# A change to a kernel

A Trainium2 kernel in Tile. Each change is traced through the code before it is run; then its result is given, and at the end why.

## The inputs

From the reference program:

~~~python
D_MODEL = 1024
BATCH = 1
SEQ = 256
DEPTH = 1
GRID_W = 64
CTX_LEN = 256
RMS_EPS = 1e-6
D_MIX = 2 * D_MODEL
HEAD_DIM = 64
SSD_WIDTH = D_MIX // 2
SSD_HEADS = SSD_WIDTH // HEAD_DIM
SSD_GROUPS = 4
SSD_HPG = SSD_HEADS // SSD_GROUPS
SSD_STATE = 128
SSD_CONV = 5
SSD_CHUNK = 128
SSD_CONV_DIM = SSD_WIDTH + 2 * SSD_GROUPS * SSD_STATE
HY_WIDTH = D_MIX - SSD_WIDTH
HY_HEADS = HY_WIDTH // HEAD_DIM
HY_ORDER = 2
HY_SHORT = 3
HY_EMB = 33
HY_BANDS = (HY_EMB - 1) // 2
HY_HIDDEN = 64
HY_TARGET = 1e-2
HY_FAST_DECAY = 0.3
HY_SLOW_DECAY = 1.5
HY_MAX_DECAY = math.log(HY_TARGET) / HY_FAST_DECAY
HY_MIN_DECAY = math.log(HY_TARGET) / HY_SLOW_DECAY
PEER_HEADS = 8
PEER_KEYS = 128
PEER_EXPERTS = PEER_KEYS * PEER_KEYS
PEER_TOPK = 16
PEER_DKEY = 256
PEER_BLOCK = 128
OFF_XBC = SSD_WIDTH
OFF_DT = OFF_XBC + SSD_CONV_DIM
OFF_HY = OFF_DT + 2 * SSD_HEADS
D_IN_PROJ = OFF_HY + (HY_ORDER + 1) * HY_WIDTH
DEPTH_2 = 2
CHUNK = 64
D_MIX_2 = D_MODEL
A_HEADS = 6
A_HEAD_DIM = 64
def setup_inputs(seed=0):
    out = dict(first_inputs(seed))
    for name, value in second_inputs(seed + 1).items():
        if name != "x":
            out[name + "_2"] = value
    return out
def setup_inputs(seed=0):
    import zlib
    import numpy as np
    out = dict(_drawn_inputs(seed))
    spreads = {}
    factors = {'ssd_d': 3.331,
     'ssd_norm': 3.019,
     'a_w_up_2': 7.981,
     'a_ln_b_2': 3.832,
     'a_v_down_2': 4.089,
     'a_v_up_2': 4.314,
     'c_ln_g_2': 3.414,
     'c_ln_b_2': 12.549}
    for name, (base, spread) in spreads.items():
        noise = np.random.default_rng([zlib.crc32(name.encode()), seed]).standard_normal(out[name].shape)
        drawn = base * np.exp(spread * noise) if base else spread * noise
        out[name] = jnp.asarray(drawn.astype(out[name].dtype))
    for name, factor in factors.items():
        out[name] = (out[name] * factor).astype(out[name].dtype)
    return out
~~~

## The kernel

This version passes the check below. Parts that the changes do not touch are left out, as marked.

~~~python
from contextlib import ExitStack
import math
import numpy as np
import concourse.bass as bass
import concourse.tile as tile
from concourse import mybir
F32 = mybir.dt.float32
F32R = mybir.dt.float32r
U32 = mybir.dt.uint32
I32 = mybir.dt.int32
AF = mybir.ActivationFunctionType
ALU = mybir.AluOpType
AX = mybir.AxisListType
PSUM = bass.MemoryType.PSUM
P = 128
T = 256
D = 1024
# ... lines 18 to 20 left out
def _pad(a):
    a = np.asarray(a, np.float32)
    out = np.zeros((P, a.shape[1]), np.float32)
    out[: a.shape[0]] = a
    return out
class Pack:
    def __init__(self):
        self.parts, self.at, self.n = [], {}, 0
    def add(self, name, a):
        a = np.asarray(a, np.float32)
        self.at[name] = (self.n, a.shape[1])
        self.n += a.shape[1]
        self.parts.append(a)
    def array(self):
        return np.ascontiguousarray(np.concatenate(self.parts, axis=1))
# ... lines 36 to 38 left out
def constants():
# ... lines 40 to 42 left out
    tri = [np.eye(P), s <= t, s < t, s >= t, s > t, np.ones((P, P)),
           np.broadcast_to(s % 32 == 0, (P, P)), (s // 64) == (t // 64)]
    out["k_tri"] = np.concatenate([np.asarray(a, np.float32) for a in tri], axis=1)
    L = T
    m, f = np.arange(P)[:, None], np.arange(P)[None, :] + 0.5
    ang = [2 * np.pi * f * (2 * m + par) / (2 * L) for par in range(2)]
# ... lines 49 to 62 left out
TRI = {"id": 0, "le": 1, "lt": 2, "ge": 3, "gt": 4, "one": 5, "sel": 6, "b64": 7}
def pack_first(x):
    pk = Pack()
# ... lines 66 to 75 left out
    pk.add("dt_bias", _pad(x["ssd_dt_bias"][0].reshape(32, 1)))
    pk.add("w1", _pad(x["hy_w1"][0]))
    pk.add("w2", _pad(x["hy_w2"][0]))
    pk.add("b1", _pad(x["hy_b1"][0][:, None]))
    pk.add("b2", _pad(x["hy_b2"][0][:, None]))
    pk.add("freq", _pad(x["hy_sin_freq"][0].T))
    rw = Pack()
    row = lambda v: np.asarray(v, np.float32).reshape(1, -1)
    rw.add("a_log", row(x["ssd_a_log"][0]))
    rw.add("filt_bias", row(x["hy_filt_bias"][0]))
    rw.add("g1b", row(x["b_mod"][0][2048:3072]))
    rw.add("g2b", row(x["b_mod"][0][5120:6144]))
    rw.add("final_norm", row(x["final_norm"]))
    return pk, rw
def host_first(x):
# ... lines 91 to 93 left out
    out["w_mod"] = np.ascontiguousarray(
        x["w_mod"][0].reshape(4, 2, P, 12, 512).transpose(3, 0, 2, 1, 4)).reshape(12, 4, P, 1024)
    w = x["w_in"][0]
    out["w_in"] = _blocks(np.concatenate([w[:, :3072], w[:, 3104:]], axis=1)).reshape(48, P, 1024)
    out["w_dt"] = np.ascontiguousarray(w[:, 3072:3104].reshape(8, P, 32).transpose(1, 0, 2)).reshape(P, 256)
# ... lines 99 to 101 left out
def weave(*gens):
    due = [0.0] * len(gens)
    left = set(range(len(gens)))
    while left:
        for i, (g, rate) in enumerate(gens):
# ... lines 107 to 111 left out
def chain(*gens):
    for g in gens:
        yield from g
def blend(main, side, n_main, n_side):
    done = 0
    for i, _ in enumerate(main):
# ... lines 118 to 120 left out
    for _ in side:
# ... lines 122 to 130 left out
class K:
    def __init__(self, ctx, tc, ins, pk_at, rw_at, dbg=None):
        self.ctx, self.tc, self.nc, self.ins = ctx, tc, tc.nc, ins
        self.pk_at, self.rw_at = pk_at, rw_at
        self.dbg = dbg
        self.more, self.turn_f, self.turn_h = None, 0, 0
        pool = lambda **k: ctx.enter_context(tc.tile_pool(**k))
        self.const = pool(name="const", bufs=1)
# ... lines 139 to 141 left out
        nc = self.nc
        npk = ins["pk"].shape[1]
        self.pk_t = self.const.tile([P, npk], F32, name="pk_t")
        nc.sync.dma_start(self.pk_t, ins["pk"])
        self.tri_t = self.const.tile([P, 8 * P], F32, name="tri")
        nc.sync.dma_start(self.tri_t, ins["k_tri"])
        self.rows = self.const.tile([P, D], F32, name="rows")
# ... lines 149 to 155 stand in the diff
        return self.tri_t[:, i * P:(i + 1) * P]
    def pk(self, name, i=0, n=1, parts=P):
        o = self.pk_at[name][0] + i
        return self.pk_t[:parts, o:o + n]
    def row(self, name, i=0, n=None, parts=P):
        o, w = self.rw_at[name]
        n = w if n is None else n
        return self.ins["rw"][0:1, o + i:o + i + n].to_broadcast([parts, n])
    def next_gain(self):
        n = next(self.gains, None)
        if n is not None:
            self.nc.sync.dma_start(self.rows, self.row(n))
    def show(self, name, ap):
        if self.dbg is not None and name in self.dbg:
            self.nc.sync.dma_start(self.dbg[name], ap)
    def split(self, src, wh, wl):
        nc = self.nc
        nc.scalar.copy(wh, src)
        nc.vector.tensor_tensor(wl, src, wh.bitcast(F32), ALU.subtract)
# ... lines 175 to 207 left out
    def rows_product(self, po, blocks, first, last):
        for tb in range(2):
            ts_ = slice(tb * P, (tb + 1) * P)
            for i, (ah, al, wh, wl) in enumerate(blocks):
                for nh in range(2):
                    ns = slice(nh * 512, (nh + 1) * 512)
                    self.mm3(po[tb * 2 + nh], ah[:, ts_], al[:, ts_], wh[:, ns], wl[:, ns], first and i == 0, last and i == len(blocks) - 1)
    def rstd_small(self, out, ss, n, eps_imm=1e-6):
        nc = self.nc
        k = ss.shape[1]
        nc.vector.tensor_scalar(out, ss, 1.0 / n, eps_imm, ALU.mult, ALU.add)
        nc.gpsimd.tensor_tensor(out, out, self.mhalf[:, :k], ALU.pow)
    def rstd(self, pst, groups, n, heads=1, eps=1e-6, floor=None):
        nc = self.nc
        c, ng = groups[0][0].shape[0], len(groups)
        ones = self.tri("one")[:c, 0:1] if heads == 1 else self.tri("b64")[:, 0:P:64]
        m = ng * 2 * heads
        pss = pst([P, 4], "pss")
        for g, terms in enumerate(groups):
            for t in range(2):
                o = (g * 2 + t) * heads
                for i, v in enumerate(terms):
                    nc.tensor.matmul(pss[:, o:o + heads], v[:, t * P:(t + 1) * P], ones, start=i == 0, stop=i == len(terms) - 1)
        r = self.small.tile([P, 4], F32, name="r4", tag="r4", bufs=2)
        if floor is None:
            nc.vector.tensor_scalar(r[:, :m], pss[:, :m], 1.0 / n, eps, ALU.mult, ALU.add)
        else:
            nc.vector.tensor_scalar(r[:, :m], pss[:, :m], floor, None, ALU.max)
        nc.gpsimd.tensor_tensor(r[:, :m], r[:, :m], self.mhalf[:, :m], ALU.pow)
        out = pst([P, ng, T], "prs")
        w = c // heads
        for g in range(ng):
            for t in range(2):
                for h in range(heads):
                    o = (g * 2 + t) * heads + h
                    nc.tensor.matmul(out[h * w:(h + 1) * w, g, t * P:(t + 1) * P], r[:, o:o + 1].to_broadcast([P, w]), self.tri("id"),
                                     start=True, stop=True)
        return out[:c]
    def sin(self, out, a, tmp):
        nc = self.nc
        M = 12582912.0
        nc.vector.tensor_scalar(tmp, a, 1.0 / (2 * math.pi), M, ALU.mult, ALU.add)
        nc.vector.tensor_scalar(tmp, tmp, M, None, ALU.subtract)
        C1 = 6.28125
        C2 = float(np.float32(2 * math.pi - C1))
        C3 = 2 * math.pi - C1 - C2
        nc.vector.scalar_tensor_tensor(a, tmp, -C1, a, ALU.mult, ALU.add)
        nc.vector.scalar_tensor_tensor(a, tmp, -C2, a, ALU.mult, ALU.add)
        nc.vector.scalar_tensor_tensor(a, tmp, -C3, a, ALU.mult, ALU.add)
        nc.vector.tensor_scalar(a, a, 3.1415925, -3.1415925, ALU.min, ALU.max)
        nc.scalar.activation(out, a, AF.Sin)
def rms_rows(k, pool, x):
    nc = k.nc
    xn = pool.tile([P, D], F32, name="xn", tag="xn", bufs=2)
    ss = k.small.tile([P, 1], F32, name="ss", tag="ss", bufs=4)
    nc.scalar.activation(xn, x, AF.Square, accum_out=ss)
# ... lines 264 to 270 left out
        pt = pst([P, 4, P], "pt")
        for j in range(4):
            nc.tensor.transpose(pt[:, j, :], src[:, (b0 + j) * P:(b0 + j + 1) * P], k.tri("id"))
# ... lines 274 to 291 left out
class Phase1:
    def __init__(self, k, x_t):
        self.k, self.x_t = k, x_t
        nc, ins = k.nc, k.ins
# ... lines 296 to 329 left out
    def pst(self, shape, name, tag="m"):
        return self.ps.tile(shape, F32, name=name, tag=tag, bufs=2)
# ... lines 332 to 338 left out
    def mod_chunk(self, nb):
        k, nc = self.k, self.k.nc
        pm = self.pst([P, 512], "pm", "pj")
# ... lines 342 to 419 left out
    def decays(self):
        k, nc, pst = self.k, self.k.nc, self.pst
# ... lines 422 to 436 left out
            nc.tensor.transpose(pd4[:, b, :], dtT[:, b * P:(b + 1) * P], k.tri("id")[:32, :32])
# ... lines 438 to 449 left out
        pr = pst([16, 2, T], "pr")
# ... lines 451 to 467 left out
        for i, (c, dr, _) in enumerate(self.combos[:6]):
            nc.vector.tensor_tensor(wst[:, i, :], wst[:, i, :], dt[:, c, dr * 16:dr * 16 + 16], ALU.mult)
    def t4(self, shape, name):
        return self.s.tile(shape, F32, name=name, tag="t4", bufs=3)
    def t2(self, shape, name):
        return self.s.tile(shape, F32, name=name, tag="t2", bufs=6)
    def t1(self, shape, name):
        return self.s.tile(shape, F32, name=name, tag="t1", bufs=4)
    def ahead(self, shape, name, size):
        return self.s.tile(shape, F32, name=name, tag="p%d" % size, bufs=2)
# ... lines 478 to 495 left out
    def ssd_group(self, g):
        k, nc, pst, dt, wst = self.k, self.k.nc, self.pst, self.dt, self.wst
        BT, xsT, CT, sz = self.pre
        bt = self.t2([P, 4, P], "bt")
        pt = pst([P, 4, P], "pbt")
        for b in range(4):
            nc.tensor.transpose(pt[:, b, :], BT.rearrange("p j t -> p (j t)")[:, b * P:(b + 1) * P], k.tri("id"))
# ... lines 503 to 508 left out
                    nc.tensor.transpose(pt[:, j, i, :], xsT[:, i].rearrange("p j t -> p (j t)")[:, (b + j) * P:(b + j + 1) * P], k.tri("id"))
# ... lines 510 to 513 left out
        bc = lambda ap: ap[:, :, None].to_broadcast([P, 4, 64])
# ... lines 515 to 538 left out
        for c in range(2):
            cs = slice(c * P, (c + 1) * P)
# ... lines 541 to 545 left out
        for i in range(2):
            Ms, Cs = [], []
            for dr in range(2):
                pR = pst([P, 2, 2, P], "pR", "x")
                h0 = 4 * g + 2 * i
                for j in range(2):
                    nc.tensor.matmul(pR[:, j], k.tri("id")[:16, h0 + j:h0 + j + 1].to_broadcast([16, P]), self.csr[:, dr, :], start=True, stop=True)
# ... lines 553 to 564 left out
            py = pst([P, 2, P], "py", "acc")
# ... lines 566 to 577 left out
            sq = self.t1([P, T], "sq")
# ... lines 579 to 585 left out
    def filters(self, w):
        k, nc, ins, pst = self.k, self.k.nc, self.k.ins, self.pst
# ... lines 588 to 593 left out
        for i, (wn, bn, kk) in enumerate((("w1", "b1", 33), ("w2", "b2", 64))):
# ... lines 595 to 597 left out
            nc.vector.tensor_scalar(a, ph, k.pk(bn, 0, 1, 64), k.pk("freq", i, 1, 64), ALU.add, ALU.mult)
            tmp = w.tile([64, T], F32, name="hb")
# ... lines 600 to 603 left out
        for nh in range(2):
            dec = w.tile([P, 2, 512], F32, name="dec")
            nc.sync.dma_start(dec, ins["k_decay"].rearrange("p (b n) -> p b n", b=2)[:, :, nh * 512:nh * 512 + 512])
            for q in range(2):
                cs = slice(nh * 512, (nh + 1) * 512)
# ... lines 609 to 645 left out
    def hyena_group(self, g):
        k, nc, pst, dft = self.k, self.k.nc, self.pst, self.dft
        uT = self.pre
        cs = slice(g * 256, g * 256 + 256)
        z = uT[0]
        for q in range(2):
# ... lines 652 to 655 left out
                    nc.tensor.transpose(pt[:, tb, i], z[:, i, tb::2], k.tri("id"))
# ... lines 657 to 680 left out
            py = pst([P, 2, 2, P], "pyh")
# ... lines 682 to 696 left out
            sq = self.t2([P, 2, T], "hsq")
# ... lines 698 to 735 left out
    def tile(self, shape, dtype, name, n=2):
        size = 1
        for x in shape[1:]:
            size *= x
        i = self.turn.get(name, 0)
        self.turn[name] = (i + 1) % n
        if (name, i) not in self.have:
            assert self.o + size <= self.v.shape[1]
            self.have[name, i] = self.o
            self.o += size
        o = self.have[name, i]
        v = self.v[:, o:o + size]
        if dtype != F32:
            v = v.bitcast(dtype)
        dims = " ".join("abcde"[:len(shape) - 1])
        return v.rearrange("p (%s) -> p %s" % (dims, dims), **dict(zip("abcde", shape[1:]))) if len(shape) > 2 else v
class Phase2:
    def __init__(self, k, x_t, s2, b2, g2):
        self.k, self.x_t = k, x_t
        nc, ins, tc = k.nc, k.ins, k.tc
# ... lines 756 to 778 left out
    def pst(self, shape, name, tag="m"):
        return self.ps.tile(shape, F32, name=name, tag=tag, bufs={"pj": 2, "m": 2, "acc": 4}[tag])
    def norm(self, x_t, s2, b2):
        k, nc = self.k, self.k.nc
        for b in range(2):
            ss = k.small.tile([P, 1], F32, name="ss", tag="ss", bufs=4)
# ... lines 785 to 802 left out
    def select(self):
# ... lines 804 to 809 left out
        for h in range(8):
            for s in range(2):
                pq = self.pst([P, 512], "pq", "pj")[:, :T]
# ... lines 813 to 884 left out
                nc.tensor.transpose(pt[:, j], v.rearrange("p h k -> p (h k)"), k.tri("id"))
# ... lines 886 to 901 left out
    def gates(self):
        k, nc, t = self.k, self.k.nc, self.t
        places = Carve(self.A, 112, P)
        for t0 in range(0, T, 4):
# ... lines 906 to 920 left out
            nc.scalar.copy(part[:, :, t0 % 16:t0 % 16 + 4].rearrange("p e t -> p t e"), pg)
# ... lines 922 to 947 left out
    def finish(self, g2):
        k, nc, x_t = self.k, self.k.nc, self.x_t
        for tb in range(2):
# ... lines 951 to 953 left out
            for nh in range(2):
                ns = slice(nh * 512, (nh + 1) * 512)
# ... lines 956 to 959 left out
            ss = k.small.tile([P, 1], F32, name="ss", tag="ss", bufs=4)
            nc.scalar.activation(x1, y, AF.Square, accum_out=ss)
            r = k.small.tile([P, 1], F32, name="rs", tag="rs", bufs=4)
            k.rstd_small(r, ss, D)
            fn = k.stream.tile([P, D], F32, name="fn", tag="wf", bufs=4)
            nc.sync.dma_start(fn, k.row("final_norm"))
            nc.vector.scalar_tensor_tensor(x_t[:, tb], y, r, fn, ALU.mult, ALU.mult)
SQ = math.exp(-0.5)
NH = 6
def constants_second():
    i = np.arange(P)
    out = {}
    lev = []
    for j in range(7):
        n = 1 << j
# ... lines 975 to 989 stand in the diff
    out["k_attn"] = np.concatenate(m, axis=1).astype(np.float32)
    j = np.arange(P)
    rows = [j, j % 32] + [np.where(j // 32 % 2 == h, j % 32, -4096) for h in range(2)]
    out["k_rows"] = np.ascontiguousarray(np.broadcast_to(np.concatenate(rows).astype(np.float32), (P, 4 * P)))
    return out
def pack_second(x, l, pk, rw):
    g = lambda n: x[n + "_2"][l]
    add = lambda n, a: pk.add("%s.%d" % (n, l), a)
    for n in ("shift_mu", "a_a0", "a_k_k", "a_k_a", "a_ln_g", "a_ln_b", "b_q_norm_g",
# ... lines 999 to 1010 stand in the diff
def host_second(x):
    out = {"positions": x["positions_2"], "a_v_up": x["a_v_up_2"][0]}
    kr = lambda w: np.concatenate([np.zeros((D, 64), np.float32), w[:, 1664:1696], np.zeros((D, 32), np.float32)], axis=1)
    for l in range(2):
        w = x["w_in_2"][l]
        out["w_in2.%d" % l] = _blocks(np.concatenate([w[:, :1664], kr(w), w[:, 1696:]], axis=1)).reshape(18, P, 1024)
        out["w_out2.%d" % l] = x["w_out_2"][l]
        out["a_up.%d" % l] = np.concatenate([x[n + "_2"][l] for n in ("a_w_up", "a_a_up", "a_g_up")], axis=0)
        out["w_uq.%d" % l] = np.ascontiguousarray(x["b_w_uq_2"][l].reshape(2, P, 576).transpose(1, 0, 2)).reshape(P, 1152)
        out["w_ukv.%d" % l] = np.ascontiguousarray(x["b_w_ukv_2"][l].reshape(P, 6, 2, 64).transpose(0, 2, 1, 3)).reshape(P, 768)
        out["w_s.%d" % l] = np.ascontiguousarray(x["c_w_s_2"][l].transpose(2, 0, 1)).reshape(P, 512)
    for n in ("gate", "up"):
        out["d_" + n] = _blocks(x["dense_w_%s_2" % n][0]).reshape(22, P, 1024)
        out["m_" + n] = np.ascontiguousarray(
# ... lines 1025 to 1027 left out
    out["router"] = np.ascontiguousarray(x["moe_router_2"][0].reshape(8, P, 8).transpose(1, 0, 2)).reshape(P, 64)
    return out
class Phase3:
    def __init__(self, k, x_t, l, shared):
        self.k, self.x_t, self.l, self.sh = k, x_t, l, shared
        nc, ins, tc = k.nc, k.ins, k.tc
# ... lines 1034 to 1043 left out
    def pst(self, shape, name, tag="m"):
        return self.ps.tile(shape, F32, name=name, tag="a" if tag == "m" else tag, bufs=2)
    def pk(self, name, i=0, n=1, parts=P):
        return self.k.pk("%s.%d" % (name, self.l), i, n, parts)
    def t(self, shape, name, tag=None):
        return self.m.tile(shape, F32, name=name, tag=tag or name, bufs=1)
    def norm(self, rows_out=None):
        k, nc, gain = self.k, self.k.nc, self.k.rows
        for b in range(2):
            ss = k.small.tile([P, 1], F32, name="ss", tag="ss", bufs=4)
            xn = k.stream.tile([P, D], F32, name="xn", tag="wf", bufs=4)
            nc.scalar.activation(xn, self.x_t[:, b], AF.Square, accum_out=ss)
            r = k.small.tile([P, 1], F32, name="rs", tag="rs", bufs=4)
            k.rstd_small(r, ss, D)
            for half in (slice(0, 512), slice(512, 1024)):
                nc.vector.scalar_tensor_tensor(xn[:, half], self.x_t[:, b, half], r, gain[:, half], ALU.mult, ALU.mult)
            def evac(b0, pt, b=b):
                at = slice(b0, b0 + 4), slice(b * P, (b + 1) * P)
# ... lines 1062 to 1078 left out
    def sums(self, tag, terms, ones, name="pn"):
        nc = self.k.nc
        pn = self.pst([P, T], name, tag)
        for i, v in enumerate(terms):
            nc.tensor.matmul(pn, self.k.tri(ones), v, start=i == 0, stop=i == len(terms) - 1)
        return pn
    def rwkv_pre(self):
        k, nc, l, t = self.k, self.k.nc, self.l, self.t
        pst = lambda shape, name: self.pst(shape, name, "a")
# ... lines 1088 to 1094 left out
        nc.sync.dma_start(w0, k.row("a_w0.%d" % l))
# ... lines 1096 to 1104 left out
        for c in range(2):
            pq = pst([P, 384], "pq")
            nc.tensor.matmul(pq, lo[0:32, c * P:(c + 1) * P], self.up[0:32], start=True, stop=True)
            nc.vector.tensor_tensor(qt[:, c], pq, w0, ALU.add)
# ... lines 1109 to 1116 left out
    def rwkv_pair(self, b, slot):
        k, nc, l, sh = self.k, self.k.nc, self.l, self.sh
        t = lambda shape, name: self.m.tile(shape, F32, name=name, tag="%s_%d" % (name, slot))
        pst = lambda shape, name: self.pst(shape, name, "r%d" % slot)
        sums = lambda terms, ones: self.sums("r%d" % slot, terms, ones)
        lev, up, lo = sh["lev"], self.up, self.lo
        cs = slice(b * P, (b + 1) * P)
# ... lines 1124 to 1128 left out
        nc.tensor.matmul(pa, up[32:64, cs], lo[32:64], start=True, stop=True)
        nc.scalar.activation(ba, pa, AF.Sigmoid, bias=self.pk("a_a0", b))
        pg = pst([P, T], "pg")
        nc.tensor.matmul(pg, up[64:128, cs], lo[64:128], start=True, stop=True)
        nc.scalar.copy(g, pg)
        yield
        sq = t([P, T], "sq")
        nrm = t([P, T], "nrm")
        nc.vector.tensor_scalar(kap, kk, self.pk("a_k_k", b), None, ALU.mult)
        nc.scalar.activation(sq, kap, AF.Square)
        pr = k.rstd(pst, [[sq]], 1.0, heads=2, floor=1e-24)
        nc.vector.tensor_tensor(kap, kap, pr[:, 0], ALU.mult)
# ... lines 1141 to 1146 left out
        if l == 0:
            self.shifted(6 + b, v)
            nc.sync.dma_start(sh["v_first"][:, b], v)
        else:
            pu = pst([P, T], "pu")
            nc.tensor.matmul(pu, self.vu[:, cs], self.vd, start=True, stop=True)
            nc.scalar.activation(nrm, pu, AF.Sigmoid, bias=self.pk("a_v0", b))
            va = self.v_all[:, b]
            nc.sync.dma_start(v, sh["v_first"][:, b])
            nc.vector.tensor_tensor(v, v, va, ALU.subtract)
# ... lines 1157 to 1161 left out
        for c in range(2):
            nc.tensor.matmul(qc[:, c].rearrange("p i t -> p (i t)"), self.qt[:, c, cs], le_lt, start=True, stop=True)
# ... lines 1164 to 1167 left out
        KR = t([P, 2, 2, P], "KR")
        BK = t([P, 2, 2, P], "BK")
        E3 = t([P, 2, P], "sq")
        for c in range(2):
            nc.scalar.activation(KR[:, c], qc[:, c], AF.Exp, bias=hm[:, c:c + 1], scale=-SQ)
            nc.scalar.activation(E3[:, c], qc[:, c, 0], AF.Exp, bias=nhm[:, c:c + 1], scale=SQ)
        nc.vector.tensor_tensor(BK[:, :, 0], E3, c2(ba), ALU.mult)
        nc.vector.tensor_tensor(KR[:, :, 1], KR[:, :, 1], c2(kap), ALU.mult)
        nc.vector.tensor_tensor(KR[:, :, 0], KR[:, :, 0], c2(r), ALU.mult)
        nc.vector.tensor_tensor(BK[:, :, 1], E3, c2(kk), ALU.mult)
        yield
# ... lines 1179 to 1204 stand in the diff
            B, Y = t([P, 4, P], "B"), t([P, 4, P], "Y")
            nc.gpsimd.tensor_tensor(B, AT, lev[:, n + 1][:, None].to_broadcast([P, 4, P]), ALU.mult)
            pY = pst([P, 4, P], "pY")
            for i in range(4):
                nc.tensor.matmul(pY[:, i], B[:, i], X[:, i], start=True, stop=True)
            nc.scalar.copy(Y, pY)
            yield
            pXT = pst([P, 4, P], "pXT")
            for i in range(4):
                nc.tensor.matmul(pXT[:, i], Y[:, i], XT[:, i], start=True, stop=True)
            if n < 6:
                pX = pst([P, 4, P], "pX")
                for i in range(4):
# ... lines 1218 to 1225 stand in the diff
                    nc.tensor.transpose(pt[:, i], s, k.tri("id"))
                nc.scalar.copy(tok, pt)
            yield
# ... lines 1229 to 1241 stand in the diff
                nc.tensor.matmul(pU[:, j], XT[:, 2 * j + c], R[:, j], start=True, stop=True)
            nc.vector.tensor_scalar(U[:, c], pU, -1.0, None, ALU.mult)
# ... lines 1244 to 1262 stand in the diff
        sq = t([P, T], "sq")
        nc.scalar.activation(sq, yT, AF.Square)
        yield
        rs = k.rstd(pst, [[sq]], 64.0, heads=2, eps=64e-5)
        nc.vector.scalar_tensor_tensor(yT, yT, self.pk("a_ln_g", b), rs[:, 0], ALU.mult, ALU.mult)
        yield
        nc.vector.scalar_tensor_tensor(kk, r, self.pk("a_r_k", b), kk, ALU.mult, ALU.mult)
        pb = sums([kk], "b64")
        nc.vector.tensor_tensor(v, pb, v, ALU.mult)
        nc.vector.scalar_tensor_tensor(yT, yT, self.pk("a_ln_b", b), v, ALU.add, ALU.add)
        nc.vector.tensor_tensor(self.oT[:, b], yT, g, ALU.mult)
        self.done.add("pair%d" % b)
        yield
    def mla(self):
        k, nc, l, t = self.k, self.k.nc, self.l, self.t
        pst = lambda shape, name: self.pst(shape, name, "a")
        sums = lambda terms, ones: self.sums("a", terms, ones)
        win = k.ins["w_in2.%d" % l]
        self.wq = t([P, 2, 576], "w_uq")
        nc.sync.dma_start(self.wq, k.ins["w_uq.%d" % l].rearrange("p (b n) -> p b n", b=2))
        self.wkv = t([P, 768], "w_ukv")
        nc.sync.dma_start(self.wkv, k.ins["w_ukv.%d" % l])
        self.cq = cq = t([P, 2, T], "cq")
        sq = t([P, 2, T], "msq")
        for b in range(2):
            nc.scalar.copy(cq[:, b], self.product(win[10 + b]))
            yield
        self.ck = ck = t([P, T], "ck")
        nc.scalar.copy(ck, self.product(win[12]))
        yield
        nc.scalar.activation(sq, cq, AF.Square)
        r = k.rstd(pst, [[sq[:, 0], sq[:, 1]]], 256.0)[:, 0]
        for b in range(2):
            nc.vector.scalar_tensor_tensor(cq[:, b], cq[:, b], self.pk("b_q_norm_g", b), r, ALU.mult, ALU.mult)
        yield
        self.kr = kr = t([P, T], "kr")
        nc.scalar.copy(kr[64:96], self.product(win[13])[64:96])
        yield
        nc.scalar.activation(sq[:, 0], ck, AF.Square)
        r = k.rstd(pst, [[sq[:, 0]]], 128.0)[:, 0]
        nc.vector.scalar_tensor_tensor(ck, ck, self.pk("b_kv_norm_g", 0), r, ALU.mult, ALU.mult)
        yield
        self.vt = vt = t([P, 2, 384], "vt")
        for c in range(2):
            pv = pst([P, 384], "pvt")
# ... lines 1308 to 1313 stand in the diff
                for g in list(heads):
                    try:
                        next(g)
                    except StopIteration:
                        heads.remove(g)
                yield
        oT = self.oT[:, 3:6]
        sq = t([P, 3, T], "w_ukv")
        nc.scalar.activation(sq, oT, AF.Square)
        r = k.rstd(pst, [[sq[:, b] for b in range(3)]], 384.0)[:, 0]
# ... lines 1324 to 1358 stand in the diff
        sc = 1.0 / math.sqrt(96.0)
        psc = pst([P, 2, T], "psc")
        for qb in range(2):
            n = (qb + 1) * P
            nc.tensor.matmul(psc[:, qb, :n], qk[:, 0, qb * P:(qb + 1) * P], qk[:, 1, :n], start=True, stop=True)
        for qb in range(2):
            n = (qb + 1) * P
            nc.vector.tensor_tensor(p[:, qb, :n], psc[:, qb, :n], sh["attn"][:, qb, :n], ALU.add)
            nc.vector.tensor_reduce(mx[:, qb:qb + 1], p[:, qb, :n], AX.X, ALU.max)
# ... lines 1368 to 1376 left out
        pt = pst([P, 2, 2, P], "ptp")
        for qb in range(2):
            for kb in range(qb + 1):
                nc.tensor.transpose(pt[:, qb, kb], p[:, qb, kb * P:(kb + 1) * P], k.tri("id"))
        nc.scalar.copy(pT[:, 0, 0], pt[:, 0, 0])
        nc.scalar.copy(pT[:, 1], pt[:, 1])
        yield
        po = pst([P, 2, P], "po")
        hp = slice(64 * (h % 2), 64 * (h % 2) + 64)
        for qb in range(2):
            for kb in range(qb + 1):
                nc.tensor.matmul(po[hp, qb], vt[:, kb, h * 64:(h + 1) * 64], pT[:, qb, kb], start=kb == 0, stop=kb == qb)
        nc.scalar.copy(self.oT[hp, 3 + h // 2], po[hp].rearrange("p q t -> p (q t)"))
        yield
    def gmlp(self):
        k, nc, l, t = self.k, self.k.nc, self.l, self.t
        pst = lambda shape, name: self.pst(shape, name, "a")
        sums = lambda terms, ones: self.sums("a", terms, ones)
        win = k.ins["w_in2.%d" % l]
        ws = t([P, 4, P], "w_s", "pT_h1")
        nc.sync.dma_start(ws, k.ins["w_s.%d" % l].rearrange("p (g t) -> p g t", g=4))
        nc.vector.tensor_tensor(ws, ws, k.tri("le")[:, None].to_broadcast([P, 4, P]), ALU.mult)
# ... lines 1399 to 1405 stand in the diff
        for i in range(2):
            nc.scalar.activation(u[:, i], self.product(win[14 + i]), AF.Gelu)
            yield
        pm = sums([v[:, 0], v[:, 1]], "one")
        for i in range(2):
            nc.vector.scalar_tensor_tensor(v[:, i], pm, -1.0 / 256, v[:, i], ALU.mult, ALU.add)
        sq = t([P, 2, T], "gsq", "pT_h0")
        nc.scalar.activation(sq, v, AF.Square)
        yield
        r = k.rstd(pst, [[sq[:, 0], sq[:, 1]]], 256.0)[:, 0]
# ... lines 1416 to 1419 left out
        vt = t([P, 2, T], "gsq", "pT_h0")
        pt = pst([P, 2, 2, P], "pgv")
        for n in range(2):
            for i in range(2):
                nc.tensor.transpose(pt[:, n, i], v[:, i, n * P:(n + 1) * P], k.tri("id"))
        nc.scalar.copy(vt, pt.rearrange("p n i c -> p n (i c)"))
        yield
        o = self.oT[:, 6:8]
        for i in range(2):
            py = pst([P, 2, P], "pgy")
            for n in range(2):
                for j in range(2):
                    g = 2 * i + j
                    nc.tensor.matmul(py[64 * j:64 * j + 64, n], vt[:, n, g * 64:(g + 1) * 64], ws[:, g], start=True, stop=True)
            ov = o[:, i].rearrange("p (n t) -> p n t", n=2)
            nc.vector.tensor_tensor(ov, py, bs[:, i, None, :].to_broadcast([P, 2, P]), ALU.add)
            nc.vector.tensor_tensor(o[:, i], o[:, i], u[:, i], ALU.mult)
        yield
        sq = t([P, 2, T], "gsq", "pT_h0")
        nc.scalar.activation(sq, o, AF.Square)
        r = k.rstd(pst, [[sq[:, 0], sq[:, 1]]], 256.0)[:, 0]
# ... lines 1441 to 1444 left out
    def out_proj(self):
# ... lines 1446 to 1461 left out
        for tb in range(2):
            for nh in range(2):
                ns = slice(nh * 512, (nh + 1) * 512)
                nc.vector.tensor_tensor(x_t[:, tb, ns], x_t[:, tb, ns], po[tb * 2 + nh], ALU.add)
def shared_second(k, pool):
    nc, ins = k.nc, k.ins
    sh = {}
# ... lines 1469 to 1497 stand in the diff
class Dense(Phase3):
    def __init__(self, k, x_t, l):
        self.k, self.x_t, self.l = k, x_t, l
        nc, tc, ins = k.nc, k.tc, k.ins
        with tc.tile_pool(name="p4w", bufs=1) as self.w, tc.tile_pool(name="p4ps", bufs=1, space=PSUM) as self.ps:
            self.hh = self.w.tile([P, 8, T], F32R, name="hh")
# ... lines 1504 to 1522 left out
            for tb in range(2):
                for nh in range(2):
                    ns = slice(nh * 512, (nh + 1) * 512)
                    nc.vector.tensor_tensor(x_t[:, tb, ns], x_t[:, tb, ns], po[tb * 2 + nh], ALU.add)
            k.more = None
    def pst(self, shape, name, tag="m"):
        return self.ps.tile(shape, F32, name=name, tag=tag, bufs=2)
class Moe(Phase3):
    ROWS = (128, 160, 128, 128, 128, 32, 32, 32)
    def __init__(self, k, x_t, l, out):
        self.k, self.x_t, self.l = k, x_t, l
        nc, tc, ins = k.nc, k.tc, k.ins
        with tc.tile_pool(name="p5w", bufs=1) as self.w, tc.tile_pool(name="p5ps", bufs=1, space=PSUM) as self.ps:
# ... lines 1536 to 1540 left out
            with tc.tile_pool(name="p5s", bufs=1) as more:
# ... lines 1542 to 1547 left out
                with tc.tile_pool(name="p5e", bufs=1) as self.e:
# ... lines 1549 to 1552 left out
                    with tc.If(over > 0):
# ... lines 1554 to 1557 left out
                        for b in range(2):
                            self.store(b, slice(0, D))
                k.more = None
    def pst(self, shape, name, tag="m"):
        return self.ps.tile(shape, F32, name=name, tag=tag, bufs={"gu": 2, "dn": 2, "sg": 2, "m": 1, "x": 1}[tag])
    def route(self, r):
# ... lines 1564 to 1570 left out
        for b in range(2):
            pl = self.pst([P, NE], "pl")
            ts_ = slice(b * P, (b + 1) * P)
            for d in range(8):
                k.mm3(pl, self.hh[:, d, ts_], self.hl[:, d, ts_], rH[:, d], rL[:, d], d == 0, d == 7)
# ... lines 1576 to 1599 left out
        nc.tensor.matmul(pp[:, 1], k.tri("one"), sel[:, 0], start=True, stop=False)
        nc.tensor.matmul(pp[:, 1], k.tri("lt"), sel[:, 1], start=False, stop=True)
        for b in range(2):
            nc.tensor.matmul(pp[:, 2], k.tri("one"), sel[:, b], start=b == 0, stop=b == 1)
# ... lines 1604 to 1616 left out
        pr = r.tile([P, 7, NE, NE], F32, name="kpr")
# ... lines 1618 to 1638 left out
    def one_hot(self, dst, kind, s, b, n=P):
# ... lines 1640 to 1686 left out
        pt = self.pst([P, T], "pt")
        for b in range(2):
            nc.tensor.transpose(pt[:, b * P:(b + 1) * P], hot[:, b].bitcast(F32), k.tri("id"))
# ... lines 1690 to 1705 left out
        pt = self.pst([P, 2, T], "pt32")
        for b in range(2):
            for h in range(2):
                nc.tensor.transpose(pt[:, h, b * P:(b + 1) * P], hot[:, b, h], k.tri("id"))
# ... lines 1710 to 1763 left out
        for _ in rest:
# ... lines 1765 to 1777 left out
        for _ in self.big(self.unit(s, hot[:, :, 0], xh, xl)):
            pass
        self.pos = keep
    def big(self, x, more=None):
# ... lines 1782 to 1822 left out
        pt = self.pst([P, 4, P], "pta")
# ... lines 1824 to 1875 left out
    def small(self, s):
# ... lines 1877 to 1881 left out
        for h in range(2):
            cs = range(4 * h, min(4 * h + 4, 7))
# ... lines 1884 to 1900 left out
                nc.tensor.transpose(pt[:, i, :n], a[:n, i * P:(i + 1) * P], k.tri("id")[:n, :n])
# ... lines 1902 to 1928 left out
def host_arrays(x):
    pk, rw = pack_first(x)
# ... lines 1931 to 1940 left out
    ins = {n: nc.dram_tensor("in_%s_dram" % n.replace(".", "_"), a.shape, mybir.dt.from_np(a.dtype), kind="ExternalInput").ap()
           for n, a in arrays.items()}
# ... lines 1943 to 1947 left out
~~~

## The check

Each version is built for the chip and then run in the instruction-level simulator with its race detector on. The run must end, and the outputs must be finite and agree with the reference within bounds. A version can fail by a data race, a semaphore race, a deadlock, NaN or inf, wrong values, a read of memory that it has not written, or a refusal by the build. The simulator fills memory that was never written with NaN and refuses most reads of bytes that still belong to an earlier tile. Tile gives a tile its slot at its first write; tiles of one tag take their slots in the order in which the code first writes them, while other ready work may be reordered; a deadlock over slots is found when the kernel is built.

## Change 1, to the kernel above

~~~diff
--- before.py
+++ after.py
@@ -149,7 +149,7 @@
         self.gains = iter(("mix_norm_g.0", "ffn_norm_g.0", "mix_norm_g.1", "ffn_norm_g.1"))
         self.eps = self.const.tile([P, 1], F32, name="eps")
         nc.vector.memset(self.eps, 1e-6)
-        self.mhalf = self.const.tile([P, 4], F32, name="mhalf")
+        self.mhalf = self.const.tile([P, 12], F32, name="mhalf")
         nc.vector.memset(self.mhalf, -0.5)
     def tri(self, name):
         i = TRI[name]
@@ -975,15 +975,8 @@
         m = (i[:, None] // (2 * n) == i[None, :] // (2 * n)) & (i[None, :] // n % 2 == 1) & (i[:, None] // n % 2 == 0)
         lev.append(m.astype(np.float32))
     out["k_lev"] = np.concatenate([lev[0].T] + lev, axis=1)
-    rot = np.zeros((P, 32), np.float32)
-    for j in range(16):
-        rot[64 + 16 + j, j] = -1.0
-        rot[64 + j, 16 + j] = 1.0
-    inv = np.zeros((P, 1), np.float32)
     f = (10000.0 ** (-np.arange(0, 32, 2, dtype=np.float64) / 32)).astype(np.float32)
-    inv[64:80, 0] = f
-    inv[80:96, 0] = f
-    out["k_rope"] = np.concatenate([rot, inv], axis=1)
+    out["k_rope"] = np.ascontiguousarray(np.broadcast_to(f, (P, 16)))
     q = np.arange(P)[:, None]
     kk = np.arange(T)[None, :]
     m = [np.where(kk // 64 <= (b * P + q) // 64, 0.0, -1e30) for b in range(2)]
@@ -999,12 +992,11 @@
               "b_kv_norm_g", "b_out_g", "c_ln_g", "c_ln_b", "c_out_g"):
         add(n, _cols(g(n)))
     add("a_r_k", _cols(g("a_r_k").reshape(-1)))
-    add("b_q_head_g", _pad(g("b_q_head_g")[:, None]))
-    add("b_k_head_g", _pad(g("b_k_head_g")[:, None]))
     if l == 1:
         add("a_v0", _cols(x["a_v0_2"][0]))
         add("a_v_down", x["a_v_down_2"][0].reshape(3, P, 16).transpose(1, 0, 2).reshape(P, 48))
     rw.add("a_w0.%d" % l, g("a_w0")[None, :])
+    rw.add("b_head_g.%d" % l, np.concatenate([g("b_q_head_g"), g("b_k_head_g")])[None, :])
     rw.add("c_b_s.%d" % l, g("c_b_s").reshape(1, -1))
     for n in ("mix_norm_g", "ffn_norm_g"):
         rw.add("%s.%d" % (n, l), g(n)[None, :])
@@ -1179,26 +1171,27 @@
         QA, QB = t([P, 2, 2, 2, P], "QA"), t([P, 2, 2, 2, P], "QB")
         X, XT = t([P, 4, P], "X"), t([P, 4, P], "XT")
         mask = le_lt.rearrange("p (i t) -> p i t", i=2)[:, None].to_broadcast([P, 2, 2, P])
-        ident = k.tri("id")[:, None].to_broadcast([P, 2, P])
-        def inner(j, i, dst):
-            hp = slice(64 * j, 64 * j + 64)
-            pm = pst([P, 2, 2, P], "pm")
+        heads = [(j, slice(64 * j, 64 * j + 64)) for j in range(2)]
+        def inner(i, dst):
+            pm = [pst([P, 2, 2, P], "pm%d" % j) for j in range(2)]
             for c in range(2):
-                nc.tensor.matmul(pm[:, c].rearrange("p i t -> p (i t)"), BK[hp, c, i], KR[hp, c].rearrange("p i t -> p (i t)"),
-                                 start=True, stop=True)
-            nc.vector.tensor_tensor(dst[:, j], pm, mask, ALU.mult)
-        for j in range(2):
-            hp = slice(64 * j, 64 * j + 64)
-            inner(j, 0, QA)
-            pA = pst([P, 2, P], "pA")
-            for c in range(2):
-                nc.tensor.matmul(pA[:, c], KR[hp, c, 1], BK[hp, c, 0], start=True, stop=True)
-            js = slice(2 * j, 2 * j + 2)
-            nc.vector.tensor_tensor(X[:, js], pA, lev[:, 0][:, None].to_broadcast([P, 2, P]), ALU.mult)
-            nc.vector.tensor_tensor(X[:, js], ident, X[:, js], ALU.subtract)
-            nc.vector.tensor_tensor(XT[:, js], QA[:, j, :, 1], lev[:, 1][:, None].to_broadcast([P, 2, P]), ALU.mult)
-            nc.vector.tensor_tensor(XT[:, js], ident, XT[:, js], ALU.subtract)
-            yield
+                for j, hp in heads:
+                    nc.tensor.matmul(pm[j][:, c].rearrange("p i t -> p (i t)"), BK[hp, c, i], KR[hp, c].rearrange("p i t -> p (i t)"),
+                                     start=True, stop=True)
+            for j, _ in heads:
+                nc.vector.tensor_tensor(dst[:, j], pm[j], mask, ALU.mult)
+        inner(0, QA)
+        yield
+        pA = pst([P, 4, P], "pA")
+        for c in range(2):
+            for j, hp in heads:
+                nc.tensor.matmul(pA[:, 2 * j + c], KR[hp, c, 1], BK[hp, c, 0], start=True, stop=True)
+        id4 = k.tri("id")[:, None].to_broadcast([P, 4, P])
+        nc.vector.tensor_tensor(X, pA, lev[:, 0][:, None].to_broadcast([P, 4, P]), ALU.mult)
+        nc.vector.tensor_tensor(X, id4, X, ALU.subtract)
+        nc.vector.tensor_tensor(XT, QA[:, :, :, 1].rearrange("p j c t -> p (j c) t"), lev[:, 1][:, None].to_broadcast([P, 4, P]), ALU.mult)
+        nc.vector.tensor_tensor(XT, id4, XT, ALU.subtract)
+        yield
         AT = QA[:, :, :, 1].rearrange("p j c t -> p (j c) t")
         tok = t([P, 4, P], "tok")
         for n in range(1, 7):
@@ -1218,8 +1211,8 @@
                     nc.tensor.matmul(pX[:, i], XT[:, i], Y[:, i], start=True, stop=True)
                 nc.vector.tensor_tensor(X, X, pX, ALU.subtract)
             nc.vector.tensor_tensor(XT, XT, pXT, ALU.subtract)
-            if n in (2, 3):
-                inner(n - 2, 1, QB)
+            if n == 3:
+                inner(1, QB)
             if n == 4:
                 pt = pst([P, 4, P], "ptok")
                 for i, s in enumerate((v[:, 0:P], v[:, P:T], BK[:, 0, 0], BK[:, 0, 1])):
@@ -1229,13 +1222,12 @@
         yT, U, S = t([P, T], "yT"), t([P, 2, 2, 64], "U"), t([P, 64], "S")
         R = t([P, 2, 64], "R")
         for c in range(2):
-            for j in range(2):
-                hp = slice(64 * j, 64 * j + 64)
-                pR = pst([P, 64], "pR")
-                nc.tensor.matmul(pR, QB[:, j, c, 1], tok[:, c, hp], start=True, stop=c == 0)
+            pR = pst([P, 2, 64], "pR")
+            for j, hp in heads:
+                nc.tensor.matmul(pR[:, j], QB[:, j, c, 1], tok[:, c, hp], start=True, stop=c == 0)
                 if c:
-                    nc.tensor.matmul(pR, KR[hp, c, 1], S[hp], start=False, stop=True)
-                nc.scalar.copy(R[:, j], pR)
+                    nc.tensor.matmul(pR[:, j], KR[hp, c, 1], S[hp], start=False, stop=True)
+            nc.scalar.copy(R, pR)
             yield
             pU = pst([P, 2, 64], "pU")
             for j in range(2):
@@ -1244,19 +1236,20 @@
             yield
             if c == 0:
                 pS = pst([P, 64], "pS")
-                for j in range(2):
-                    hp = slice(64 * j, 64 * j + 64)
-                    nc.tensor.matmul(pS[hp], tok[:, 2, hp], U[:, 0, j], start=True, stop=False)
-                    nc.tensor.matmul(pS[hp], tok[:, 3, hp], tok[:, 0, hp], start=False, stop=True)
+                for j, hp in heads:
+                    nc.tensor.matmul(pS[hp], tok[:, 3, hp], tok[:, 0, hp], start=True, stop=False)
+                for j, hp in heads:
+                    nc.tensor.matmul(pS[hp], tok[:, 2, hp], U[:, 0, j], start=False, stop=True)
                 nc.vector.tensor_scalar(S, pS, em[:, 0:1], em[:, 1:2], ALU.mult, ALU.mult)
-            for j in range(2):
-                hp = slice(64 * j, 64 * j + 64)
-                py = pst([P, P], "py")
-                nc.tensor.matmul(py[hp], U[:, c, j], QA[:, j, c, 0], start=True, stop=False)
-                nc.tensor.matmul(py[hp], tok[:, c, hp], QB[:, j, c, 0], start=False, stop=c == 0)
-                if c:
+            py = pst([P, P], "py")
+            for j, hp in heads:
+                nc.tensor.matmul(py[hp], tok[:, c, hp], QB[:, j, c, 0], start=True, stop=False)
+            for j, hp in heads:
+                nc.tensor.matmul(py[hp], U[:, c, j], QA[:, j, c, 0], start=False, stop=c == 0)
+            if c:
+                for j, hp in heads:
                     nc.tensor.matmul(py[hp], S[hp], KR[hp, c, 0], start=False, stop=True)
-                nc.scalar.copy(yT[hp, c * P:(c + 1) * P], py[hp])
+            nc.scalar.copy(yT[:, c * P:(c + 1) * P], py)
             yield
         pm = sums([yT], "b64")
         nc.vector.scalar_tensor_tensor(yT, pm, -1.0 / 64, yT, ALU.mult, ALU.add)
@@ -1308,6 +1301,7 @@
             nc.tensor.matmul(pv, ck[:, c * P:(c + 1) * P], self.wkv[:, 384:], start=True, stop=True)
             nc.scalar.copy(vt[:, c], pv)
         yield
+        yield from self.mla_rows()
         for b in range(3):
             heads = [self.mla_head(2 * b + j, j) for j in range(2)]
             while heads:
@@ -1324,35 +1318,56 @@
         for b in range(3):
             nc.vector.scalar_tensor_tensor(oT[:, b], oT[:, b], self.pk("b_out_g", b), r, ALU.mult, ALU.mult)
         yield
+    def mla_rows(self):
+        k, nc, sh, t = self.k, self.k.nc, self.sh, self.t
+        pst = lambda shape, name: self.pst(shape, name, "a")
+        gn = t([P, 2, 96], "gn")
+        nc.sync.dma_start(gn, k.row("b_head_g.%d" % self.l).rearrange("p (i n) -> p i n", i=2))
+        self.qkr = t([P, 2, 2, 6, 96], "qkr")
+        sq, ss, r, tmp = t([P, 6, 96], "qksq"), t([P, 2, 6], "qkss"), t([P, 2, 6], "qkrs"), t([P, 2, 6, 32], "qkt")
+        for b in range(2):
+            ts_ = slice(b * P, (b + 1) * P)
+            x = self.qkr[:, b]
+            for h in range(2):
+                pq = pst([P, 288], "pqr")
+                for i in range(2):
+                    nc.tensor.matmul(pq, self.cq[:, i, ts_], self.wq[:, i, h * 288:(h + 1) * 288], start=i == 0, stop=i == 1)
+                nc.scalar.copy(x[:, 0, 3 * h:3 * h + 3], pq.rearrange("p (h n) -> p h n", h=3))
+            yield
+            pk_ = pst([P, 384], "pkr")
+            nc.tensor.matmul(pk_, self.ck[:, ts_], self.wkv[:, :384], start=True, stop=True)
+            nc.vector.tensor_copy(x[:, 1, :, :64], pk_.rearrange("p (h n) -> p h n", h=6))
+            pr = pst([P, 32], "pro")
+            nc.tensor.transpose(pr, self.kr[64:96, ts_], k.tri("id")[64:96, 64:96])
+            nc.scalar.copy(x[:, 1, :, 64:], pr[:, None, :].to_broadcast([P, 6, 32]))
+            yield
+            for i in range(2):
+                nc.scalar.activation(sq, x[:, i], AF.Square)
+                nc.vector.tensor_reduce(ss[:, i], sq, AX.X, ALU.add)
+            k.rstd_small(r.rearrange("p i h -> p (i h)"), ss.rearrange("p i h -> p (i h)"), 96.0)
+            yield
+            nc.vector.tensor_tensor(x, x, r[:, :, :, None].to_broadcast([P, 2, 6, 96]), ALU.mult)
+            nc.vector.tensor_tensor(x, x, gn[:, :, None, :].to_broadcast([P, 2, 6, 96]), ALU.mult)
+            yield
+            flat = lambda ap: ap.rearrange("p i h n -> p (i h) n")
+            rope, tf = flat(x)[:, :, 64:], flat(tmp)
+            tab = lambda v, a, n: v[:, b].rearrange("p s n -> p (s n)")[:, None, a:a + n].to_broadcast([P, 12, n])
+            for i in range(2):
+                nc.vector.tensor_tensor(tf[:, :, 16 * i:16 * i + 16], rope[:, :, 16 - 16 * i:32 - 16 * i], tab(sh["sin"], 16 * i, 16), ALU.mult)
+            nc.vector.tensor_tensor(rope, rope, tab(sh["cos"], 0, 32), ALU.mult)
+            nc.vector.tensor_tensor(rope, rope, tf, ALU.add)
+            yield
     def mla_head(self, h, j):
         k, nc, sh = self.k, self.k.nc, self.sh
         t = lambda shape, name: self.m.tile(shape, F32, name=name, tag="%s_h%d" % (name, j))
         pst = lambda shape, name: self.pst(shape, name, "a")
-        wq, wkv, cq, ck, kr, vt = self.wq, self.wkv, self.cq, self.ck, self.kr, self.vt
-        flat = lambda ap: ap.rearrange("p i t -> p (i t)")
+        vt = self.vt
         qk = t([96, 2, T], "qk")
-        pq = pst([96, T], "pqh")
+        pt = pst([96, 2, T], "pqk")
         for i in range(2):
-            nc.tensor.matmul(pq, wq[:, i, h * 96:(h + 1) * 96], cq[:, i], start=i == 0, stop=i == 1)
-        nc.scalar.copy(qk[:, 0], pq)
-        pk_ = pst([64, T], "pkh")
-        nc.tensor.matmul(pk_, wkv[:, h * 64:(h + 1) * 64], ck, start=True, stop=True)
-        nc.scalar.copy(qk[:64, 1], pk_)
-        nc.vector.tensor_copy(qk[64:96, 1], kr[64:96])
-        yield
-        sq = t([P, 2, T], "qsq")[:96]
-        nc.scalar.activation(sq, qk, AF.Square)
-        pr = k.rstd(pst, [[sq[:, 0]], [sq[:, 1]]], 96.0)
-        for i, gn in enumerate(("b_q_head_g", "b_k_head_g")):
-            nc.vector.scalar_tensor_tensor(qk[:, i], qk[:, i], self.pk(gn, 0, 1, 96), pr[:, i], ALU.mult, ALU.mult)
-        yield
-        pr = pst([P, 2, T], "prot")
-        ro = slice(64, 96)
-        nc.tensor.matmul(flat(pr[ro]), sh["rot"][ro], flat(qk[ro]), start=True, stop=True)
-        bc = lambda v: v[ro, None, :].to_broadcast([32, 2, T])
-        nc.vector.tensor_tensor(qk[ro], qk[ro], bc(sh["cos"]), ALU.mult)
-        nc.vector.tensor_tensor(sq[ro], pr[ro], bc(sh["sin"]), ALU.mult)
-        nc.vector.tensor_tensor(qk[ro], qk[ro], sq[ro], ALU.add)
+            for b in range(2):
+                nc.tensor.transpose(pt[:, i, b * P:(b + 1) * P], self.qkr[:, b, i, h], k.tri("id"))
+        (nc.scalar.copy if j else nc.vector.tensor_copy)(qk, pt)
         yield
         p, pT = t([P, 2, T], "prob"), t([P, 2, 2, P], "pT")
         mx, sm = t([P, 2], "mx"), t([P, 2], "sm")
@@ -1399,7 +1414,7 @@
         bs = t([P, 2, P], "b_s")
         for g in range(4):
             nc.sync.dma_start(bs[64 * (g % 2):64 * (g % 2) + 64, g // 2], k.row("c_b_s.%d" % l, g * P, P, parts=64))
-        u, v = t([P, 2, T], "gu", "qsq_h0"), t([P, 2, T], "gv", "prob_h0")
+        u, v = t([P, 2, T], "gu", "qk_h0"), t([P, 2, T], "gv", "prob_h0")
         for i in range(2):
             nc.scalar.activation(v[:, i], self.product(win[16 + i]), AF.Gelu)
             yield
@@ -1469,29 +1484,28 @@
     lev = pool.tile([P, 8, P], F32, name="lev")
     nc.sync.dma_start(lev, ins["k_lev"].rearrange("p (n t) -> p n t", n=8))
     sh["lev"] = lev
-    rp = pool.tile([P, 33], F32, name="rp")
-    nc.sync.dma_start(rp, ins["k_rope"])
-    sh["rot"] = rp[:, :32]
     at = pool.tile([P, 2, T], F32, name="attn")
     nc.sync.dma_start(at, ins["k_attn"].rearrange("p (b n) -> p b n", b=2))
     sh["attn"] = at
     sh["v_first"] = k.dram.tile([P, 3, T], F32, name="v_first")
-    ro = slice(64, 96)
-    sn = pool.tile([P, T], F32, name="sin")
-    cs = pool.tile([P, T], F32, name="cos")
+    sn = pool.tile([P, 2, 2, 16], F32, name="sin")
+    cs = pool.tile([P, 2, 2, 16], F32, name="cos")
     with k.tc.tile_pool(name="rope", bufs=1) as tp:
-        pi = tp.tile([P, T], I32, name="pos_i")
-        nc.sync.dma_start(pi[ro], ins["positions"][0:1, :].to_broadcast([32, T]))
-        ang = tp.tile([P, T], F32, name="ang")
-        nc.vector.tensor_copy(ang[ro], pi[ro])
-        nc.vector.tensor_scalar(ang[ro], ang[ro], rp[ro, 32:33], None, ALU.mult)
-        tmp = tp.tile([P, T], F32, name="ang_k")
-        k.sin(sn[ro], ang[ro], tmp[ro])
-        nc.vector.tensor_scalar(ang[ro], ang[ro], math.pi / 2, None, ALU.add)
-        nc.vector.tensor_scalar(tmp[ro], ang[ro], math.pi, -2 * math.pi, ALU.is_gt, ALU.mult)
-        nc.vector.tensor_tensor(ang[ro], ang[ro], tmp[ro], ALU.add)
-        nc.vector.tensor_scalar(ang[ro], ang[ro], 3.1415925, -3.1415925, ALU.min, ALU.max)
-        nc.scalar.activation(cs[ro], ang[ro], AF.Sin)
+        t = lambda name, dtype=F32, shape=(P, 2, 16): tp.tile(list(shape), dtype, name=name)
+        fr, pi, pf = t("freq", shape=(P, 16)), t("pos_i", I32, (P, 2)), t("pos_f", shape=(P, 2))
+        nc.sync.dma_start(fr, ins["k_rope"])
+        nc.sync.dma_start(pi, ins["positions"].rearrange("o (b p) -> p (o b)", p=P))
+        nc.vector.tensor_copy(pf, pi)
+        ang, tmp = t("ang"), t("ang_k")
+        nc.vector.tensor_tensor(ang, fr[:, None, :].to_broadcast([P, 2, 16]), pf[:, :, None].to_broadcast([P, 2, 16]), ALU.mult)
+        k.sin(sn[:, :, 1], ang, tmp)
+        nc.vector.tensor_scalar(sn[:, :, 0], sn[:, :, 1], -1.0, None, ALU.mult)
+        nc.vector.tensor_scalar(ang, ang, math.pi / 2, None, ALU.add)
+        nc.vector.tensor_scalar(tmp, ang, math.pi, -2 * math.pi, ALU.is_gt, ALU.mult)
+        nc.vector.tensor_tensor(ang, ang, tmp, ALU.add)
+        nc.vector.tensor_scalar(ang, ang, 3.1415925, -3.1415925, ALU.min, ALU.max)
+        for i in range(2):
+            nc.scalar.activation(cs[:, :, i], ang, AF.Sin)
     sh["sin"], sh["cos"] = sn, cs
     return sh
 NE = 8
~~~

### Trace

1. The hunks, in order.
- `mhalf` grows from [P,4] to [P,12].
- `k_rope` becomes 16 frequencies per partition. The head gains move from `pk` columns to the row `b_head_g`.
- `inner` handles both heads, with two PSUM tiles `pm0`, `pm1` of tag `r<slot>`, bufs 2. `pA` becomes one [P,4,P] tile for both heads.
- `inner(1, QB)` runs once, at n = 3.
- `pR` becomes one [P,2,64] tile, copied once.
- `pS` and `py` groups are interleaved over heads, with one `py` tile.
- New `mla_rows`: tiles `gn`, `qkr`, `qksq`, `qkss`, `qkrs`, `qkt`, PSUM tag "a".
- `mla_head` transposes `qkr` into `pqk`, [96,2,T].
- gmlp `u` moves to tag `qk_h0`.
- `sin` and `cos` become [P,2,2,16], indexed by token.

2. `mhalf`. `rstd_small` in `mla_rows` has k = 12 and reads `mhalf[:, :12]`, which the memset writes in full. The GpSimd operands `r` and `mhalf` are both in SBUF, which is legal for that engine.

3. `inner`. Each `pm[j]` is 2·2·128·4 = 2048 B, one bank. The matmul order is (c0,j0), (c0,j1), (c1,j0), (c1,j1). j0 reads `BK[0:64]` and writes `pm0`; j1 reads `BK[64:128]` and writes `pm1`. Do two row tiles meet in a bank? The two tiles are live together, so they lie in different banks. They take both slots of the tag. At n = 3, `pY` has been freed by its copy, and `pXT`, `pX` are freed by the subtractions into `X`, `XT`, none of which needs `pm`, so the slots come free without a cycle. `QB` is first read after the n loop.

4. `pA = pst([P, 4, P], "pA")` is 4·128·4 = 2048 B, one bank. The line is `nc.tensor.matmul(pA[:, 2 * j + c], KR[hp, c, 1], BK[hp, c, 0], start=True, stop=True)`. The trips are:
- c0 j0: operands on partitions 0–63, output bytes 0–511.
- c0 j1: operands on partitions 64–127, bytes 1024–1535.
- c1 j0: partitions 0–63, bytes 512–1023.
- c1 j1: partitions 64–127, bytes 1536–2047.

M is 128, so each output covers all four quadrants of the bank. The index 2j+c matches the old `js` slices, and every matmul is its own group, so the values are right if the writes land.

5. Do those writes collide? The Trainium skill, "TensorE: Matmul & The Clock Gate", says the row of the tile position follows the operands' start partition, and that matmuls in distinct row groups run concurrently, starting a few ns apart. K = 64 at partition 0 and K = 64 at partition 64 are two row tiles of one tiling. The Trainium skill, "PSUM — Partial Sum Buffer", says two TensorE writes from different row tiles of one tiling mode into one bank and quadrant raise a collision, even on disjoint columns, and that software must order them.

What orders trip 1 and trip 2? They write disjoint columns and only read `KR` and `BK`, so no data dependency joins them. Between two TensorE instructions Tile gives queue order only. In-order start and end does not keep their writes from overlapping in time. The old code allocated `pA` inside `for j in range(2)`, one tile per head. The second head therefore had another bank, or reused a slot only after the release by the reader of the earlier tile. That separation is gone, and no printed line replaces it. This is a PSUM bank conflict, present in every call of `rwkv_pair`.

6. `pR`, [P,2,64], 512 B in one bank. For c = 0, both matmuls have K = 128, with start and stop, on columns 0–63 and 64–127, which is clean. For c = 1 the order is:
- j0 start, K = 128;
- j0 accumulate, row tile 0–63;
- j1 start, K = 128;
- j1 accumulate, row tile 64–127.

Does the j1 start damage head 0? It clears the written-bits of the bank but not the data, and head 0's group has already stopped, so the sum survives. The two K = 64 writes share the bank but are separated by a full-array matmul that uses both row groups. A conflict there is less clear than in step 5, and it comes later.

7. `pS` and `py`. j0 writes partitions 0–63 (quadrants 0–1) and j1 writes 64–127 (quadrants 2–3). A start clears only the quadrants it writes, so the j1 start leaves head 0's bits set and the second matmul accumulates. The terms are only reordered. The last `py` pair at c = 1 uses `S[hp]`, `KR[hp, c, 0]` in different row tiles, but their outputs fall in different quadrants, so bank and quadrant never coincide. `nc.scalar.copy(yT[:, c * P:(c + 1) * P], py)` reads 128 partitions, all written.

8. `mla_rows` writes and shapes.
- `pqr`: 288 columns are three heads of 96; h = 0, 1 fill `x[:, 0, 0:6]`.
- `pkr`: `wkv[:, :384]` holds the six key blocks of 64 and fills `x[:, 1, :, :64]`.
- `pro`: the transpose of `kr[64:96, ts_]` (32×128) gives [128,32], with the identity block on the same partitions 64–95. `kr[64:96]` was written earlier in `mla`. The copy fills `x[:, 1, :, 64:]`.

All of `x` is thus written before the Square. `sq` is reused for i = 0, 1 on one tracked tile. `ss` sums over 96 and is scaled by 1/96, as before.

9. Rope values. The old `rot` gave out[j] = −x[80+j] and out[16+j] = x[64+j]. In the new code, i = 0 gives `tf[0:16] = rope[16:32]·sn[b,0]` with `sn[:, :, 0]` = −sin, and i = 1 gives `tf[16:32] = rope[0:16]·sin`. These agree. `tf` is formed before `rope` is multiplied by cos. The position at (p, b) is token b·128+p, matching `ts_`. That DMA has 256 one-element runs; how the builder treats it is not decided by printed lines.

10. `mla_head`. `qkr[:, b, i, h]` is [128,96] and its transpose fills `pt[:, i, b*P:(b+1)*P]`. The tile is 2048 B, all four writes use full rows, and the copy follows on ACT or DVE, both of which may read PSUM. `u` on `qk_h0` needs 2048 B per partition, the same as `qk`. The order of gmlp relative to mla is left out.

11. SBUF space. Added per partition: `qkr` 9216, `qksq` 2304, `qkt` 1536, `gn` 768, about 100 for `qkss` and `qkrs`, in all about 13.9 KB. Removed: two `qsq` tags, 4096, and about 1.7 KB from `sin`, `cos` and `rp`. Net growth is about 8 KB. The pool totals are left out, so the sum cannot be formed.

12. Weighing. The values, first writes and slot cycles all check out on the printed lines. A build refusal for space or for the positions DMA would come first, but nothing printed shows one. The fault that is shown is the `pA` loop: consecutive matmuls from row tiles 0 and 64 write one bank on all quadrants with nothing between them. It stands on every schedule, ahead of the weaker `pR` case. The forecast is a PSUM bank conflict reported at the first `rwkv_pair`.

Verdict before the run: it fails with a data race (chance of passing: 9 in 100).

### Result

The version failed with a data race.

~~~text
PsumBankConflict: PSUM bank conflict (core 0): PE WRITE(pA_15433) and the earlier PE WRITE(pA_15433) both use PSUM bank 5, partitions 0-31, and nothing orders them: the earlier instruction is PE instruction #7621 and engine PE is only synchronized with PE instructions through #7609. PSUM collision: two Tensor Engine matmuls from different row tiles (stationary operands at SBUF partitions 0 and 64, tiling mode 64x128) write the same PSUM bank quadrant (partitions 0-127 and 0-127) without ordering. The PE array runs different row tiles of one tiling mode concurrently; on trn2 this is NRT error 1004 (PSUM_COLLISION) at 4 or more fp32 columns per matmul and silently wrong sums at 1-2 columns.
Prior Instruction I-15434 :  PE Matmult wait:S[DVE_49]>=2251 out=[dt.float32@pA_15433_set:[[512, 128], [1, 128]]] in=[dt.float32@BK_15318_set:[[512, 64], [1, 128]], dt.float32@KR_15317_set+128:[[512, 64], [1, 128]]] start_tensor_calc=True stop_tensor_calc=True tile_size=(64, 128) tile_position=(0, 0) 
Current Instruction I-15435 :  PE Matmult out=[dt.float32@pA_15433_set+256:[[512, 128], [1, 128]]] in=[dt.float32@BK_15318_set+32768:[[512, 64], [1, 128]], dt.float32@KR_15317_set+32896:[[512, 64], [1, 128]]] start_tensor_calc=True stop_tensor_calc=True tile_size=(64, 128) tile_position=(64, 0) 
~~~

## Trying a fix

Step 5 found this: instruction I-15434 (position (0, 0)) and I-15435 (position (64, 0)) are its trips 1 and 2, both in `pA_15433`, bank 5. A repair must give each head its own bank; step 6's `pR` shares the slip at c = 1 and is split too.

~~~diff
--- before.py
+++ after.py
@@ -1183,10 +1183,11 @@
         inner(0, QA)
         yield
-        pA = pst([P, 4, P], "pA")
+        pA = [pst([P, 2, P], "pA%d" % j) for j in range(2)]
         for c in range(2):
             for j, hp in heads:
-                nc.tensor.matmul(pA[:, 2 * j + c], KR[hp, c, 1], BK[hp, c, 0], start=True, stop=True)
+                nc.tensor.matmul(pA[j][:, c], KR[hp, c, 1], BK[hp, c, 0], start=True, stop=True)
         id4 = k.tri("id")[:, None].to_broadcast([P, 4, P])
-        nc.vector.tensor_tensor(X, pA, lev[:, 0][:, None].to_broadcast([P, 4, P]), ALU.mult)
+        for j, _ in heads:
+            nc.vector.tensor_tensor(X[:, 2 * j:2 * j + 2], pA[j], lev[:, 0][:, None].to_broadcast([P, 2, P]), ALU.mult)
         nc.vector.tensor_tensor(X, id4, X, ALU.subtract)
         nc.vector.tensor_tensor(XT, QA[:, :, :, 1].rearrange("p j c t -> p (j c) t"), lev[:, 1][:, None].to_broadcast([P, 4, P]), ALU.mult)
@@ -1223,10 +1224,11 @@
         R = t([P, 2, 64], "R")
         for c in range(2):
-            pR = pst([P, 2, 64], "pR")
+            pR = [pst([P, 64], "pR%d" % j) for j in range(2)]
             for j, hp in heads:
-                nc.tensor.matmul(pR[:, j], QB[:, j, c, 1], tok[:, c, hp], start=True, stop=c == 0)
+                nc.tensor.matmul(pR[j], QB[:, j, c, 1], tok[:, c, hp], start=True, stop=c == 0)
                 if c:
-                    nc.tensor.matmul(pR[:, j], KR[hp, c, 1], S[hp], start=False, stop=True)
-            nc.scalar.copy(R, pR)
+                    nc.tensor.matmul(pR[j], KR[hp, c, 1], S[hp], start=False, stop=True)
+            for j, _ in heads:
+                nc.scalar.copy(R[:, j], pR[j])
             yield
             pU = pst([P, 2, 64], "pU")
~~~

The two `pA` tiles, like the two `pR` tiles, are live together and so lie in different banks; the tag's two slots hold them, as they hold `pm0` and `pm1`. Each tile is released by its own reader before `pY` or `pU` needs the slot, so no cycle arises. The `py` heads write different quadrants and need no split. What remains is a value or race fault in the later `mla_rows` code that the stop hid. Chance of passing: 85 in 100.

The patched version passed the check.

The run confirms in the simulator, not on a chip, that one tile per head in `pA` ends the conflict, and the patched version meets no later fault. The patch cures it. That a repair "must give each head its own bank" is too strict: ordering one row tile's writes after the other's would also meet the rule. That `pR` "shares the slip" is unproven: a full-array matmul stands between its K = 64 writes, and no run tested that hunk alone. Given up are the single multiply from `pA` and the single copy into `R`; the interleaved head loops stay.

## Why change 1 failed

The rule comes from the message and the Trainium skill, "PSUM — Partial Sum Buffer": different row tiles of one tiling mode may not write one bank and quadrant unordered, even on disjoint columns. Before the change, `pA` was allocated inside `for j in range(2)`, so no `pA` tile took writes from both row tiles.

A chip would be harmed: by that page and the message, matmuls of 4 or more fp32 columns raise error 1004, and these write 128.

The trace in hindsight. Step 5 decided it, on the trips of step 4.

Steps 9, 10 and 11 stopped at builder behaviour or left-out lines. The version was built and simulated, so neither the SBUF growth nor the positions DMA was refused. The patched version leaves `pS`, `py`, `mla_rows`, `mla_head` and the rope tables unchanged, which bears out steps 7 to 10 in the simulator only. The `pR` doubt of step 6 stays open: the first run stopped at `pA`, and the patched version splits `pR`.

To carry over. When a change merges per-head PSUM tiles into one tile, check for matmuls whose operands start at different partitions (here 0 and 64) and whose outputs share a bank and quadrant. Disjoint columns and queue order do not separate them; one live PSUM tile per row tile does, and so would a wait that orders one row tile's writes after the other's.
